# FFN opening schedule and PSUM bank pairing, full-height low-part query product in the attention scores, and relocation of the lambda dot products and of one norm statistic

A Trainium2 kernel in Tile, reviewed for correctness before it was run.

## The reference

~~~python
import math
import jax
import jax.numpy as jnp
from jax import lax
import numpy as np
D_MODEL = 1024
BATCH = 1
SEQ = 128
DEPTH = 2
DEC_BATCH = 1
DEC_SEQ = 512
PAST_LEN = 128
GRID_W = 64
POOL_WINDOWS = (2, 4, 8, 16)
POOL_GROUPS = 4
POOL_CH = D_MODEL // 16
POOL_WIDTH = POOL_GROUPS * POOL_CH
FNET_HEADS = 4
FNET_CH = D_MODEL // 16
FNET_WIDTH = FNET_HEADS * FNET_CH
ATTN_HEADS = 4
QK_DIM = D_MODEL // 16
V_DIM = 2 * QK_DIM
Q_WIDTH = ATTN_HEADS * 2 * QK_DIM
ATTN_WIDTH = ATTN_HEADS * V_DIM
IN_WIDTH = POOL_WIDTH + FNET_WIDTH + 2 * Q_WIDTH + ATTN_WIDTH
MIX_WIDTH = POOL_WIDTH + FNET_WIDTH + ATTN_WIDTH
IN_SPLITS = (POOL_WIDTH, POOL_WIDTH + FNET_WIDTH, POOL_WIDTH + FNET_WIDTH + Q_WIDTH, POOL_WIDTH + FNET_WIDTH + 2 * Q_WIDTH)
D_FF = 2816
N_MOD = 9
ROPE_BASE = 10000.0
ROPE_AXIS_DIM = QK_DIM // 2
Q_BLOCK = 128
ATTN_SCALE = QK_DIM ** -0.5
EPS = 1e-6
kernel_name = 'hybrid_pool_fourier_diffattn_prefix_step'
def rmsnorm(x, g):
    xf = x.astype(jnp.float32)
    y = xf * lax.rsqrt(jnp.mean(xf * xf, axis=-1, keepdims=True) + EPS)
    return (y * g.astype(jnp.float32)).astype(x.dtype)
def adaln_params(cond, ada_w, ada_b):
    m = jax.nn.silu(cond) @ ada_w + ada_b
    return m.reshape(cond.shape[:-1] + (N_MOD, D_MODEL))
def mod_norm(x, g, mod, s):
    return rmsnorm(x, g) * (1 + mod[..., 3 * s + 1, :]) + mod[..., 3 * s, :]
def swiglu(h, wi, wo):
    a, b = jnp.split(h @ wi, 2, axis=-1)
    return (jax.nn.silu(a) * b) @ wo
def multiscale_pool(p, pool_w, pool_scale):
    B, L, _ = p.shape
    pf = p.reshape(B, L, POOL_GROUPS, POOL_CH).astype(jnp.float32)
    cs = jnp.concatenate([jnp.zeros_like(pf[:, :1]), jnp.cumsum(pf, axis=1)], axis=1)
    t = np.arange(L)
    outs = []
    for g, w in enumerate(POOL_WINDOWS):
        lo = np.clip(t - w // 2, 0, L)
        hi = np.clip(t + w // 2, 0, L)
        cnt = (hi - lo).astype(np.float32)
        mean = (cs[:, hi, g] - cs[:, lo, g]) / cnt[None, :, None]
        outs.append(mean - pf[:, :, g])
    d = jnp.stack(outs, axis=2).astype(p.dtype)
    y = jnp.einsum('blgc,gcd->blgd', d, pool_w).reshape(B, L, POOL_WIDTH)
    return y * pool_scale
def fourier_mix(f, fnet_w):
    B, L, _ = f.shape
    fg = f.reshape(B, L, FNET_HEADS, FNET_CH).astype(jnp.float32)
    z = jnp.fft.fft2(fg, axes=(1, 3), norm='ortho').real.astype(f.dtype)
    return jnp.einsum('blgc,gcd->blgd', z, fnet_w).reshape(B, L, FNET_WIDTH)
def axial_rope_tables(L):
    rows = L // GRID_W
    row = jnp.repeat(jnp.arange(rows, dtype=jnp.float32), GRID_W)
    col = jnp.tile(jnp.arange(GRID_W, dtype=jnp.float32), rows)
    inv = 1.0 / (ROPE_BASE ** (jnp.arange(0, ROPE_AXIS_DIM, 2, dtype=jnp.float32) / ROPE_AXIS_DIM))
    ang_r = row[:, None] * inv[None, :]
    ang_c = col[:, None] * inv[None, :]
    return (jnp.cos(ang_r), jnp.sin(ang_r), jnp.cos(ang_c), jnp.sin(ang_c))
def _rotate(x, cos, sin):
    cos = cos[:, None, None, :]
    sin = sin[:, None, None, :]
    x1, x2 = jnp.split(x, 2, axis=-1)
    return jnp.concatenate([x1 * cos - x2 * sin, x2 * cos + x1 * sin], axis=-1)
def apply_axial_rope(x, tables):
    cos_r, sin_r, cos_c, sin_c = tables
    xf = x.astype(jnp.float32)
    xr = _rotate(xf[..., :ROPE_AXIS_DIM], cos_r, sin_r)
    xc = _rotate(xf[..., ROPE_AXIS_DIM:], cos_c, sin_c)
    return jnp.concatenate([xr, xc], axis=-1).astype(x.dtype)
def diff_attention(q, k, v, lam):
    B, Lq = q.shape[0], q.shape[1]
    nb = Lq // Q_BLOCK
    qb = jnp.moveaxis(q.reshape((B, nb, Q_BLOCK) + q.shape[2:]), 1, 0)
    def one_block(qblk):
        s = jnp.einsum('bqhcd,bkhcd->bchqk', qblk, k, preferred_element_type=jnp.float32) * ATTN_SCALE
        p = jax.nn.softmax(s, axis=-1)
        w = p[:, 0] - lam * p[:, 1]
        return jnp.einsum('bhqk,bkhd->bqhd', w.astype(v.dtype), v)
    o = lax.map(one_block, qb)
    return jnp.moveaxis(o, 0, 1).reshape((B, Lq) + v.shape[2:])
def token_mix(h, ctx_k, ctx_v, lam, lam_init, w_in, w_out, q_norm_g, k_norm_g, attn_out_g, pool_w, pool_scale, fnet_w):
    B, L, _ = h.shape
    u = h @ w_in
    p, f, q, k, v = jnp.split(u, IN_SPLITS, axis=-1)
    q = rmsnorm(q.reshape(B, L, ATTN_HEADS, 2, QK_DIM), q_norm_g)
    k = rmsnorm(k.reshape(B, L, ATTN_HEADS, 2, QK_DIM), k_norm_g)
    v = v.reshape(B, L, ATTN_HEADS, V_DIM)
    if ctx_k is None:
        o = diff_attention(q, k, v, lam)
    else:
        tables = axial_rope_tables(L)
        q = apply_axial_rope(q, tables)
        k = apply_axial_rope(k, tables)
        ck = ctx_k.reshape(ctx_k.shape[:3] + (2, QK_DIM)).astype(k.dtype)
        k_all = jnp.concatenate([ck, k], axis=1)
        v_all = jnp.concatenate([ctx_v.astype(v.dtype), v], axis=1)
        o = diff_attention(q, k_all, v_all, lam)
    o = rmsnorm(o, attn_out_g) * (1.0 - lam_init)
    mixed = jnp.concatenate([multiscale_pool(p, pool_w, pool_scale), fourier_mix(f, fnet_w), o.reshape(B, L, ATTN_WIDTH)], axis=-1)
    return mixed @ w_out, k.reshape(B, L, ATTN_HEADS, 2 * QK_DIM), v
def trunk_layer(x, mod, ctx_k, ctx_v, lam, lam_init, norm_g, ffn1_wi, ffn1_wo, ffn2_wi, ffn2_wo, w_in, w_out, q_norm_g, k_norm_g, attn_out_g, pool_w, pool_scale, fnet_w):
    h = mod_norm(x, norm_g[0], mod, 0)
    x = x + 0.5 * mod[..., 2, :] * swiglu(h, ffn1_wi, ffn1_wo)
    h = mod_norm(x, norm_g[1], mod, 1)
    y, k, v = token_mix(h, ctx_k, ctx_v, lam, lam_init, w_in, w_out, q_norm_g, k_norm_g, attn_out_g, pool_w, pool_scale, fnet_w)
    x = x + mod[..., 5, :] * y
    h = mod_norm(x, norm_g[2], mod, 2)
    x = x + 0.5 * mod[..., 8, :] * swiglu(h, ffn2_wi, ffn2_wo)
    return x, k, v
def setup_inputs(seed: int = 0) -> dict:
    key = jax.random.key(seed)
    ks = jax.random.split(key, 25)
    def nrm(i, shape, s):
        return jax.random.normal(ks[i], shape, jnp.float32) * s
    return {
        'x_prompt': nrm(0, (BATCH, SEQ, D_MODEL), 1.0),
        'x_sample': nrm(1, (DEC_BATCH, DEC_SEQ, D_MODEL), 1.0),
        'cache_k': nrm(2, (DEC_BATCH, DEPTH, PAST_LEN, ATTN_HEADS, 2 * QK_DIM), 1.0),
        'cache_v': nrm(3, (DEC_BATCH, DEPTH, PAST_LEN, ATTN_HEADS, V_DIM), 1.0),
        'c': nrm(4, (DEC_BATCH, D_MODEL), 1.0),
        'c_ctx': nrm(5, (D_MODEL,), 1.0),
        'norm_g': 1.0 + nrm(6, (DEPTH, 3, D_MODEL), 0.1),
        'ada_w': nrm(7, (DEPTH, D_MODEL, N_MOD * D_MODEL), 0.5 * D_MODEL ** -0.5),
        'ada_b': nrm(8, (DEPTH, N_MOD * D_MODEL), 0.02),
        'ffn1_wi': nrm(9, (DEPTH, D_MODEL, 2 * D_FF), D_MODEL ** -0.5),
        'ffn1_wo': nrm(10, (DEPTH, D_FF, D_MODEL), D_FF ** -0.5),
        'ffn2_wi': nrm(11, (DEPTH, D_MODEL, 2 * D_FF), D_MODEL ** -0.5),
        'ffn2_wo': nrm(12, (DEPTH, D_FF, D_MODEL), D_FF ** -0.5),
        'w_in': nrm(13, (DEPTH, D_MODEL, IN_WIDTH), D_MODEL ** -0.5),
        'w_out': nrm(14, (DEPTH, MIX_WIDTH, D_MODEL), MIX_WIDTH ** -0.5),
        'q_norm_g': 1.0 + nrm(15, (DEPTH, QK_DIM), 0.1),
        'k_norm_g': 1.0 + nrm(16, (DEPTH, QK_DIM), 0.1),
        'lam_q1': nrm(17, (DEPTH, QK_DIM), 0.1),
        'lam_k1': nrm(18, (DEPTH, QK_DIM), 0.1),
        'lam_q2': nrm(19, (DEPTH, QK_DIM), 0.1),
        'lam_k2': nrm(20, (DEPTH, QK_DIM), 0.1),
        'attn_out_g': 1.0 + nrm(21, (DEPTH, V_DIM), 0.1),
        'pool_w': nrm(22, (DEPTH, POOL_GROUPS, POOL_CH, POOL_CH), POOL_CH ** -0.5),
        'pool_scale': 1.0 + nrm(23, (DEPTH, POOL_WIDTH), 0.1),
        'fnet_w': nrm(24, (DEPTH, FNET_HEADS, FNET_CH, FNET_CH), FNET_CH ** -0.5),
    }
def reference(x_prompt, x_sample, cache_k, cache_v, c, c_ctx, norm_g, ada_w, ada_b, ffn1_wi, ffn1_wo, ffn2_wi, ffn2_wo, w_in, w_out, q_norm_g, k_norm_g, lam_q1, lam_k1, lam_q2, lam_k2, attn_out_g, pool_w, pool_scale, fnet_w):
    xp = x_prompt
    xs = x_sample
    ks_new = []
    vs_new = []
    for l in range(DEPTH):
        lam_init = 0.8 - 0.6 * math.exp(-0.3 * l)
        lam = (jnp.exp(jnp.sum(lam_q1[l].astype(jnp.float32) * lam_k1[l].astype(jnp.float32)))
               - jnp.exp(jnp.sum(lam_q2[l].astype(jnp.float32) * lam_k2[l].astype(jnp.float32))) + lam_init)
        lw = (norm_g[l], ffn1_wi[l], ffn1_wo[l], ffn2_wi[l], ffn2_wo[l], w_in[l], w_out[l],
              q_norm_g[l], k_norm_g[l], attn_out_g[l], pool_w[l], pool_scale[l], fnet_w[l])
        mod_ctx = adaln_params(c_ctx, ada_w[l], ada_b[l])
        mod_lat = adaln_params(c, ada_w[l], ada_b[l])[:, None]
        xp, k_l, v_l = trunk_layer(xp, mod_ctx, None, None, lam, lam_init, *lw)
        ks_new.append(k_l)
        vs_new.append(v_l)
        xs, _, _ = trunk_layer(xs, mod_lat, cache_k[:, l], cache_v[:, l], lam, lam_init, *lw)
    new_cache_k = jnp.stack(ks_new, axis=1)
    new_cache_v = jnp.stack(vs_new, axis=1)
    return (xp, xs, new_cache_k, new_cache_v)
_drawn_inputs = setup_inputs
def setup_inputs(seed=0):
    import zlib
    import numpy as np
    out = dict(_drawn_inputs(seed))
    spreads = {}
    factors = {'q_norm_g': 5.733,
     'lam_q1': 8.0,
     'lam_k1': 7.757,
     'lam_q2': 2.868,
     'lam_k2': 8.0,
     'attn_out_g': 2.683,
     'pool_scale': 2.994}
    for name, (base, spread) in spreads.items():
        noise = np.random.default_rng([zlib.crc32(name.encode()), seed]).standard_normal(out[name].shape)
        drawn = base * np.exp(spread * noise) if base else spread * noise
        out[name] = jnp.asarray(drawn.astype(out[name].dtype))
    for name, factor in factors.items():
        out[name] = (out[name] * factor).astype(out[name].dtype)
    return out
~~~

## The kernel before

This version passed the check below.

Parts that the change does not touch are left out, as marked.

~~~python
import math
from collections import deque
import numpy as np
import concourse.bass as bass
import concourse.tile as tile
from concourse import mybir
from concourse.masks import make_identity
F32 = mybir.dt.float32
F32R = mybir.dt.float32r
I32 = mybir.dt.int32
AF = mybir.ActivationFunctionType
ALU = mybir.AluOpType
AX = mybir.AxisListType
D = 1024
L = 2
NLAT = 512
NCTX = 128
NT = NLAT + NCTX
DFF = 2816
NFF = DFF // 128
KD = D // 128
EPS = 1e-6
FFG = (4, 2, 4, 4, 4, 4)
FIRST = 4
SLOT = 2048
NSLOT = 8
USE = {
# ... lines 28 to 31 left out
PADW = 672
ADA_AT = (1, 5)
ON_POOL = (
# ... lines 35 to 37 left out
NORM_KS = ((), (), (), ((0, 1), ()), ((2, 3), ()), ((4, 5), ()), ((6, 7), ()), ((), (0, 1)))
# ... lines 39 to 44 left out
MIX, FFN = Geo(256, 128), Geo(320, 80)
CH = (slice(0, 64), slice(64, 128))
QV, VV, INV = 0, 1280, 2816
FFU = 2 * NFF + sum(g * KD // 8 for g in FFG)
MXU = 12 + 4 + 2 + 6
LAYER_U = 2 * FFU + MXU
class Conv:
    def __init__(self, key, units, src, prep=None, frees=(), n=512, early=False):
        self.key, self.units, self.src, self.prep, self.frees, self.n = key, units, src, prep, frees, n
        self.early, self.at = early, None
class Kernel:
    def __init__(self, tc, A):
        self.tc, self.nc, self.A = tc, tc.nc, A
    def slot(self, shape, dtype, name):
        i = self.freeslots.popleft()
        t = self.pool.tile(shape, dtype, name=name, tag=f"s{i}")
# ... lines 61 to 63 left out
    def big(self, b):
        t = [self.pool.tile([128, n, NT], F32R, name="av", tag=f"big{b}{n}") for n in (6, 2)]
        return lambda i: t[i // 6][:, i % 6, :]
    def psum(self, name="ps"):
        return self.pp.tile([128, 2, 512], F32, name=name, tag="ps")
# ... lines 69 to 153 left out
    def w_dma(self):
        while self.loads and self.rawfree and self.loads[0] not in self.raws:
            u, i = self.loads.popleft(), self.rawfree.popleft()
            if i < 5:
                tag = f"raw{i}" if i < 3 else f"ada{4 - i}"
                raw = self.rawp.tile([128, 1024], F32, name="raw", tag=tag, bufs=1)[:]
# ... lines 160 to 164 left out
            self.raws[u] = (i, raw, self.now)
    def w_split(self, force=False):
        nc = self.nc
        if not self.convs:
# ... lines 169 to 229 left out
    def more_raws(self, ids):
# ... lines 231 to 233 left out
        if 5 in ids:
            self.sc_lent = True
            self.scraw = self.pool.tile([128, 2, 1024], F32, name="scraw", tag="sc")
# ... lines 237 to 271 left out
    def ada_load(self):
        while self.ada_todo and self.ada_free and not self.ada_stop:
# ... lines 274 to 276 left out
            if buf == "sc":
                t = self.pool.tile([128, 2, 1024], F32, name="ada", tag="sc")
                self.nc.sync.dma_start(out=t[:], in_=src.rearrange("n p k -> p n k"))
                w = [t[:, i, :] for i in range(2)]
            else:
                w = []
                for i, (pool, tag) in enumerate(((self.rawp, "ada0"), (self.pool, "big12"))):
                    t = pool.tile([128, 1024], F32, name="ada", tag=tag, bufs=1)
# ... lines 285 to 287 left out
    def ada_burst(self, pairs):
# ... lines 289 to 300 left out
        row = self.sp.tile([128, 128], F32, name="arow", tag="arow", bufs=1)
# ... lines 302 to 337 left out
    def ada_tick(self):
        self.ada_rest()
        if self.sc_lent and not any(i in self.rawon or self.raw_busy(i) for i in (5, 6)):
            self.sc_lent = False
            self.ada_free.append("sc")
        if self.ada_two and "two" not in self.ada_free and not any(r[3] == "two" for r in self.ada_raw):
# ... lines 344 to 357 left out
    def mm3(self, out, w, x, start, stop):
        mm = self.nc.tensor.matmul
        mm(out, w[0], x[0], start=start, stop=False)
        mm(out, w[0], x[1], start=False, stop=False)
        mm(out, w[1], x[0], start=False, stop=stop)
    def rsqrt(self, v, y, a):
        nc = self.nc
# ... lines 365 to 372 left out
    def rsqrt_pool(self, v, y, a):
        nc = self.nc
        nc.gpsimd.tensor_scalar(
            out=y.bitcast(I32), in0=v.bitcast(I32), scalar1=-0.5, scalar2=float(0x5F3759DF),
            op0=ALU.mult, op1=ALU.add,
        )
        for _ in range(3):
            nc.gpsimd.tensor_tensor(a, y, y, op=ALU.mult)
            nc.gpsimd.tensor_tensor(a, a, v, op=ALU.mult)
            nc.gpsimd.tensor_scalar(out=a, in0=a, scalar1=-0.5, scalar2=1.5, op0=ALU.mult, op1=ALU.add)
            nc.gpsimd.tensor_tensor(y, a, y, op=ALU.mult)
    def split_store(self, hi, lo, src, scale=None):
        nc = self.nc
        if scale is None:
            nc.scalar.activation(hi, src, AF.Copy)
            nc.vector.tensor_tensor(lo, src, hi.bitcast(F32), op=ALU.subtract)
        else:
            nc.scalar.activation(hi, src, AF.Identity, scale=scale)
            nc.vector.scalar_tensor_tensor(
                out=lo, in0=src, scalar=scale, in1=hi.bitcast(F32), op0=ALU.mult, op1=ALU.subtract
            )
    def ntile(self, name, n):
        self.nturn[name] ^= 1
        o = 384 * self.nturn[name]
        return self.nb[name][:, o : o + n]
    def sq_acc(self, g, d, eng=None):
        nc = self.nc
        xd = self.x[:, d, slice(*self.geo.half[g])]
        if d == 0:
            self.acc_live += 1
            self.acc[g] = self.ntile("acc", self.geo.n[g])
            nc.scalar.activation(self.acc[g], xd, AF.Square)
        else:
            sq = self.ntile("sq", self.geo.n[g])
            nc.scalar.activation(sq, xd, AF.Square)
            eng = eng or (nc.vector if self.geo is FFN and g == 0 and d > 4 else nc.gpsimd)
            eng.tensor_tensor(self.acc[g], sq, self.acc[g], op=ALU.add)
    def norm_ss(self, g):
# ... lines 411 to 414 left out
        for c in range(n):
            nc.tensor.matmul(
                ps[:m, 0, c : c + 1], self.acc[g][:, c * m : c * m + m], self.ones, start=True, stop=True,
            )
        v, y, a = (self.sp.tile([128, 4], F32, name=nm, tag=nm)[:m, :n] for nm in ("nv", "ny", "na"))
# ... lines 420 to 425 left out
    def norm_bc(self, g):
# ... lines 427 to 429 left out
        for c in range(w // m):
            nc.tensor.matmul(
                ps[:, 0, c * m : c * m + m], self.rtok[g][:, c : c + 1].to_broadcast([m, 128]),
                self.ident[:m, :m], start=True, stop=True,
            )
        y = self.ntile("y", w)
        nc.scalar.copy(y, ps[:, 0, :w])
        self.rstd[g] = y
# ... lines 438 to 452 left out
    def new_h(self):
        self.h = [
            [self.pool.tile([128, 4, NT], F32R, name=f"h{i}{j}", tag=f"H{2 * i + j}") for j in range(2)]
# ... lines 456 to 459 left out
    def norm_lo(self, l, s, g, k, t, pieces):
        o = self.geo.half[g][0]
        for c0, c1, cond in pieces:
            hi, lo = (self.hk(i, k)[:, c0:c1] for i in range(2))
            self.nc.vector.scalar_tensor_tensor(
                out=lo, in0=t[:, c0 - o : c1 - o], scalar=self.mod(l, 3 * s, k, cond),
                in1=hi.bitcast(F32), op0=ALU.add, op1=ALU.subtract,
            )
    def norm_ks(self, l, s, g, ks, piece=0):
        t, p = None, self.geo.pieces[g][piece : piece + 1]
        for k in ks:
            u = self.norm_scaled(l, s, g, k, self.ntile("t", self.geo.n[g]), p)
            self.norm_shift(l, s, g, k, u, self.hk(0, k)[:, slice(*self.geo.half[g])], p)
            if t is not None:
# ... lines 474 to 477 left out
    def hf_tile(self, g):
        if g:
            t = self.pool.tile([128, 3, 1280], F32, name="hf", tag="big16")
            self.hf[1] = [t[:, i, :] for i in range(2)]
            self.x4 = t[:, 2, :]
        else:
            self.hf[0] = [
                self.pool.tile([128, 1280], F32, name="hf", tag=f"big{i}2")[:] for i in range(2)
# ... lines 486 to 491 left out
    def xop(self, name, tag):
        t = self.pool.tile([128, 2, 1280], F32R, name=name, tag=tag)
# ... lines 494 to 496 left out
    def x_lo(self, name, src):
        hi, lo = self.X[name]
        self.nc.vector.tensor_tensor(lo, src, hi.bitcast(F32), op=ALU.subtract)
    def hf_second(self, l, s, step):
        nc = self.nc
        if step == 0:
            self.norm_ss(1)
        elif step == 1:
            self.norm_bc(1)
# ... lines 506 to 554 left out
    def down(self, l, s, pieces, nxt, get, free, ahead, rest=None):
# ... lines 556 to 559 left out
        for g in (1, 0):
            pss = {}
            for d, ks in self.late(n, ahead) if g else [(d, range(n)) for d in range(KD)]:
# ... lines 563 to 583 left out
                if g == 0:
                    if nxt is not None and nxt[1] == 1:
                        if d == 1:
                            self.ada_second(False)
                            while self.ada_raw or self.ada_todo:
                                self.now += 2
# ... lines 590 to 594 left out
                            self.new_h()
                            self.norm_ss(1)
                        elif d == 2:
                            self.norm_bc(1)
# ... lines 599 to 629 left out
    def prod(self, key, x, out, start):
        mm = self.nc.tensor.matmul
        _, w0, w1 = self.block(key)
        x0, x1 = self.X[x]
        for i, (w, v) in enumerate(((w0, x0), (w1, x0), (w0, x1))):
            for k in range(4):
                mm(
                    out, w[:, k * 128 : k * 128 + 128], v[:, k * 320 : k * 320 + 320],
                    start=start and i == k == 0, stop=i == 2 and k == 3, skip_group_check=not start,
                )
        self.block_free(key)
    def ffn(self, l, s, gate, nxt):
# ... lines 642 to 646 left out
        half = [slice(*self.geo.half[g]) for g in range(2)]
        tt, add, sub, mul = nc.vector.tensor_tensor, ALU.add, ALU.subtract, ALU.mult
        def av(n):
            aps = []
            for tag, m in [(f"s{vslots[0]}", 3), (f"s{vslots[1]}", 3), ("big02", 2), ("big12", 2)]:
                if len(aps) < 2 * n:
                    t = self.pool.tile([128, m, NT], F32R, name="av", tag=tag)
# ... lines 654 to 656 left out
        def end(n=2):
            for _ in range(min(n, len(ends))):
                ends.pop(0)()
        def gated(p, g):
            h = half[g]
            tt(p["b"][:, h], p["a"][:, h], p["b"][:, h] if g == 0 or p["early"] else p["D"], op=mul)
        def finish(p, pair):
# ... lines 664 to 668 left out
            ends.append(lambda: tt(lo, b, hi.bitcast(F32), op=sub))
        def banks(p, names):
            t = self.psum()
            for i, n in enumerate(names):
                p[n] = t[:, i, :320]
        def step(p, name, now=None, pump=99):
# ... lines 675 to 692 left out
            else:
                if name == "A11":
                    nc.scalar.activation(p["a"][:, half[0]], bank, AF.Silu)
                tt(p["b"][:, half[0]], bank, p["b"][:, half[0]], op=sub if p["neg"] else add)
                p["neg"] = False
            if now is not None:
                now()
# ... lines 700 to 704 left out
        def new(j):
            a, b = (self.tp.tile([128, PADW], F32, name=n, tag="t" + n)[:, :NT] for n in "ab")
            return {"j": j, "neg": True, "early": j < FIRST, "a": a, "b": b}
        def first():
            self.hold = True
            ps = [new(0), new(1)] + [{"j": j, "neg": True, "early": True} for j in (2, 3)]
            for p, ab in zip(ps[2:], (("y", "t"), ("acc", "sq"))):
                p["a"], p["b"] = (self.nb[n][:, :NT] for n in ab)
            def st(name, j, now=None, pump=0):
                if name == "S2":
                    banks(ps[j], "DC")
                elif name in ("S1", "S6"):
                    banks(ps[j], "A" if name == "S1" else "E")
                step(ps[j], name, now, pump)
            def last(name, j):
                st(name, j, lambda: finish(ps[j], pairs[j]))
            for j in range(2):
                st("S2", j)
                if self.hooks:
                    self.hooks.pop(0)()
                    self.pump(n=2)
            b1 = self.hf[1]
            tt(self.x4, b1[1], b1[0], op=sub)
            self.x_hi("X4", self.x4)
            if self.rtok[0] is None:
                self.norm_ss(0)
            self.prep((f, "S5", 2))
            self.prep((f, "S5", 3))
            self.x_lo("X4", self.x4)
            self.pump(n=4)
            st("S2", 2)
            self.norm_bc(0)
            self.hf_tile(0)
            b2 = self.hf[0]
            self.hf_ks(l, s, 0, range(4, 8))
            self.xop("B22", "H1")
            self.x_hi("B22", b2[1])
            self.prep((f, "S1", 0))
            st("A22", 0)
            st("S2", 3)
            self.hf_ks(l, s, 0, range(4))
            for j in range(1, FIRST):
                st("A22", j)
            self.x_lo("B22", b2[1])
            self.wcap = 6
            assert self.wslots <= 6
            vslots.extend(self.freeslots.popleft() for _ in range(2))
            x1, x3 = (
                self.pool.tile([128, 1280], F32, name="x13", tag=f"s{vslots[i]}")[:] for i in range(2)
            )
            P = self.pool.tile([128, 3, 1280], F32R, name="P", tag="big06")
            self.X["X3"] = (P[:, 0, :], P[:, 1, :])
            self.xop("X1", "H0")
            self.pump(n=2)
            tt(x3, b2[0], b2[1], op=sub)
            self.x_hi("X3", x3)
            tt(x1, b1[0], b2[1], op=add)
            (nc.gpsimd if "X7" in ON_POOL[f != (0, 0)] else nc.vector).tensor_tensor(b2[1], b1[1], b2[1], op=add)
            self.x_hi("X1", x1)
            self.x_lo("X3", x3)
            st("S5", 0)
            self.x_lo("X1", x1)
            (nc.gpsimd if "X6" in ON_POOL[f != (0, 0)] else nc.vector).tensor_tensor(b2[0], b1[0], b2[0], op=add)
            self.prep((f, "S1", 1))
            st("S5", 1)
            Q = self.pool.tile([128, 3, 1280], F32R, name="Q", tag="big16")
# ... lines 771 to 779 left out
            self.x_hi("X6", b2[0])
            self.ada_second(True)
            pairs = av(FFG[0])
            if l == s == 0:
# ... lines 784 to 810 left out
            self.pump()
            st("S7", 3)
            if l == s == 0:
                self.ada_tick()
            end()
            last("S6", 3)
            self.pump()
            end()
            self.hold = False
            self.pump()
            if self.ada_todo or s == 0:
                self.less_raws((4, 5, 6))
                self.ada_stop = False
            return pairs
        j0 = 0
        for gi, gn in enumerate(FFG):
            pairs = first() if gi == 0 else None
            for j in range(FIRST if gi == 0 else j0, j0 + gn):
                p = new(j)
                if s and j == NFF - 2:
                    self.ada_stop = True
                banks(p, "DC")
                banks(p, "AE")
                step(p, "S2")
                end(1)
                step(p, "S5")
                end()
                step(p, "A22")
                self.ada_tick()
                step(p, "A11")
                step(p, "S1")
                if l == s == 0:
                    self.ada_tick()
                step(p, "S6")
                if pairs is None:
                    pairs = av(gn)
                step(p, "S7", lambda: finish(p, pairs[j - j0]))
            end()
            pieces = [self.cut(p) for p in pairs]
            n = len(pieces)
            per = 4 // n
            def get(d):
                _, hi, lo = self.block((f, "D", (gi, d // per)))
                o = d % per * n * 128
# ... lines 855 to 860 left out
            else:
                if s == 0:
                    self.less_raws((3,))
                else:
                    self.ada_second(False)
                    while self.ada_raw:
                        self.now += 4
# ... lines 868 to 875 left out
    def mix_consts(self, l):
        nc, A = self.nc, self.A
        t = self.pool.tile([128, 2048], F32, name="mixc", tag="sc")
# ... lines 879 to 884 left out
        for i in (1, 0):
            nc.sync.dma_start(out=self.rope[i], in_=A["cs"])
            for j in range(2):
                g = self.gqk[:, 2 * i + j, :].unsqueeze(1).to_broadcast([128, 4, 64])
                nc.gpsimd.tensor_tensor(self.rope[i][:, j], self.rope[i][:, j], g, op=ALU.mult)
        nc.sync.dma_start(out=self.fblk, in_=A["fblk"][l].rearrange("t p n -> p t n"))
        self.c64 = self.tp.tile([128, PADW], F32, name="c64", tag="tb")[:, :256].rearrange("p (t n) -> p t n", t=2)
# ... lines 892 to 894 left out
    def fourier_consts(self, cw):
# ... lines 896 to 898 left out
        for ct in range(2):
            for j in range(2):
                nc.tensor.matmul(
                    ps[:, ct, j * 128 : (j + 1) * 128], self.c64[:, j, :], self.fblk[:, ct, :],
                    start=True, stop=True,
                )
        nc.scalar.copy(self.cw, ps[:, :, :256])
    def pool_windows(self, pp, inv):
        nc = self.nc
        steps = []
        def add(out, a, b, op):
            steps.append(lambda: nc.gpsimd.tensor_tensor(out(), a(), b(), op=op))
        for i in range(2):
            p = pp[i]
            bufs = {}
            def buf(n, bufs=bufs):
                if n not in bufs:
                    bufs[n] = self.tp.tile([128, PADW], F32, name="win", tag="tb")
# ... lines 917 to 933 left out
            add(
                lambda p=p: p[:, 8:664], lambda buf=buf: buf(1)[:, 8:664], lambda p=p: p[:, 8:664],
                ALU.subtract,
            )
        return steps
    def qk_chain(self, ps, t, i, hp, out):
        nc = self.nc
        f3 = lambda ap: ap.rearrange("p (h d) -> p h d", d=64)
        src, o3 = f3(ps), f3(out)
        sq = self.ntile("sq", 256)
        nc.scalar.activation(sq, ps, AF.Square)
        if t < 4:
            t1 = self.ntile("t", 256)
            t2 = self.ntile("sq", 256)
            cos = self.rope[i][:, 0, t, :].unsqueeze(1).to_broadcast([128, 4, 64])
            nc.vector.tensor_tensor(f3(t1), src, cos, op=ALU.mult)
# ... lines 950 to 959 left out
    def qk_scale(self, i, hp, ts, ahead=2):
# ... lines 961 to 963 left out
        c = 1.0 / 64 if i else 1.0
        (nc.vector if ahead == 1 else nc.gpsimd).tensor_scalar(
            out=v, in0=v, scalar1=c, scalar2=64 * c * EPS, op0=ALU.mult, op1=ALU.add
        )
        a = self.sp.tile([128, 5, 4], F32, name="sa", tag="sqa", bufs=1)[:, n, :]
# ... lines 969 to 971 left out
        r = self.sp.tile([128, 5, 4], F32, name="sr", tag="sqr", bufs=1)[:, n, :]
# ... lines 973 to 982 left out
        self.defer.append((self.tick + 2, scale))
    def flush(self, ps, every=False):
        nc = self.nc
        self.tick += 1
# ... lines 987 to 1002 left out
    def k_store(self, todo, ps):
        nc = self.nc
        ops = [
            (c, dst, ps[CH[c], j, hs])
            for j, (hp, t, _) in enumerate(todo) for c in range(2) for hs, dst in self.kdst(hp, c, t + 1)
        ]
        for c, dst, src in ops:
            nc.scalar.activation(dst[CH[c]], src, AF.Copy)
        for c, dst, src in ops:
            nc.vector.tensor_tensor(dst[CH[1 - c]], src, dst[CH[c]].bitcast(F32), op=ALU.subtract)
    def kdst(self, hp, c, j):
        both = slice(0, 2)
# ... lines 1015 to 1029 left out
    def seg_tile(self, ps, w, t):
        mm = self.nc.tensor.matmul
        self.now += 2
        for k in range(KD):
            wk = w[k // 4][:, :, k % 4, :]
            h0, h1 = (self.hk(i, k)[:, t * 128 : t * 128 + 128] for i in range(2))
            mm(ps[:, 0, :256], h0, wk[:, 0, :], start=(k == 0), stop=False)
            mm(ps[:, 0, :256], h1, wk[:, 0, :], start=False, stop=False)
            mm(ps[:, 0, :256], h0, wk[:, 1, :], start=False, stop=(k == KD - 1))
    def table(self, func):
        self.nc.scalar.activation(self.junk, self.ones, func)
# ... lines 1041 to 1061 left out
    def kqv_start(self, l, hp):
        nc, A = self.nc, self.A
        t = self.pool.tile([128, 6 * NT], F32, name="kqv", tag=f"big{hp}6")
        self.kqv.append(t)
        cols = slice(hp * 256, hp * 256 + 256)
        nc.sync.dma_start(out=self.vt(hp, 0), in_=A["cv"][l][:, cols])
        ck = self.tp.tile([128, PADW], F32, name="ck", tag="ta")[:, :256]
        nc.sync.dma_start(out=ck, in_=A["ck"][l][:, cols])
        nc.sync.dma_start(out=t[:, INV : INV + PADW], in_=A["inv"][hp])
        return ck
    def q_T(self, ps, hp, t, h):
        q = self.kqv[hp][:, QV + t * 256 + h * 128 : QV + t * 256 + h * 128 + 128]
        self.nc.tensor.transpose(ps[:, 0, 384:512], q, self.ident[:])
        self.qps = ps[:, 0, 384:512]
    def q_hi(self):
        for c in range(2):
            for o in (CH[c], CH[1 - c]):
                self.nc.scalar.activation(self.qs[o, c, :], self.qps[CH[c]], AF.Copy)
    def q_lo(self):
        for c in range(2):
            r = CH[c]
            self.nc.vector.tensor_tensor(
                self.qs[r, 2, :], self.qps[r], self.qs[r, c, :].bitcast(F32), op=ALU.subtract
            )
    def scores(self, n, hp, t, h):
        nc = self.nc
        mm = nc.tensor.matmul
        nk = 640 if t < 4 else 128
        wid = nk // 2 if t < 4 else 128
        ss = []
        for c in range(2):
            ps = self.psum("sc")
            k = self.keys(hp, c, h, t)
            r = CH[c]
            for g in range(nk // wid):
                kg = k[:, g * wid : (g + 1) * wid]
                mm(ps[:, g, :wid], self.qs[:, c, :], kg, start=True, stop=False)
                mm(ps[:, g, :wid], self.qs[r, 2, :], kg[r], start=False, stop=True)
            ss.append(ps[:, : nk // wid, :wid])
        self.ssps = ps
        if self.fin and self.fin[0][0] < n - 2:
            self.out_T(ps)
        return ss
    def softmax(self, n, hp, t, h, ss, sums):
        nc = self.nc
        nk = 640 if t < 4 else 128
        wid = nk // 2 if t < 4 else 128
        hh = 2 * hp + h
        mx = self.sp.tile([128, 2], F32, name="mx", tag="mx")
        nb = self.sp.tile([128, 2], F32, name="nb", tag="nb")
        rq = self.rq[:, t, 2 * hh : 2 * hh + 2]
        P = [self.att[2 * (n % 2) + c][:, :nk] for c in range(2)]
        for c in range(2):
            k = slice(c, c + 1)
            nc.vector.tensor_reduce(mx[:, k], ss[c], axis=AX.XY, op=ALU.max)
            nc.vector.scalar_tensor_tensor(
                out=nb[:, k], in0=mx[:, k], scalar=-1.0, in1=rq[:, k], op0=ALU.mult, op1=ALU.mult
            )
            nc.scalar.activation(
                P[c].rearrange("p (g n) -> p g n", n=wid), ss[c], AF.Exp, bias=nb[:, k],
                scale=rq[:, k], accum_out=sums[:, k],
            )
        return P
    def difference(self, P, sums):
        nc = self.nc
        rec = self.sp.tile([128, 1], F32, name="rec", tag="rec")
        nc.vector.reciprocal(rec[:], sums[:, 1:2])
        nr = self.sp.tile([128, 1], F32, name="nr", tag="nr")
# ... lines 1130 to 1152 left out
    def values(self, n, hp, t, h, ps):
# ... lines 1154 to 1162 left out
        if h == 0:
            self.oS = self.ntile("acc", 256)
            self.oss = self.sp.tile([128, 4], F32, name="oss", tag="ss")[:, :2]
        nc.scalar.copy(self.oS[:, h * 128 : h * 128 + 128], ps[:, 1, 256:384])
        junk = self.ntile("t", 128)
        nc.scalar.activation(junk, ps[:, 1, 256:384], AF.Square, accum_out=self.oss[:, h : h + 1])
    def out_norm(self, n, hp, t, s0):
        nc = self.nc
        f3 = lambda ap: ap.rearrange("p (h d) -> p h d", d=128)
        e, v, a, r = (self.sp.tile([128, 4], F32, name=nm, tag=nm)[:, :2] for nm in ("oe", "ov", "oa", "or"))
        nc.gpsimd.tensor_tensor(e, s0, s0, op=ALU.mult)
        nc.gpsimd.tensor_scalar(out=e, in0=e, scalar1=128 * EPS, scalar2=None, op0=ALU.mult)
        nc.gpsimd.tensor_tensor(v, self.oss, e, op=ALU.add)
        nc.gpsimd.tensor_scalar(out=v, in0=v, scalar1=1.0 / 128, scalar2=None, op0=ALU.mult)
        self.rsqrt_pool(v, r, a)
        on = self.ntile("y", 256)
        nc.gpsimd.tensor_tensor(f3(on), f3(self.oS), r.unsqueeze(2).to_broadcast([128, 2, 128]), op=ALU.mult)
        self.fin.append((n, hp, t, on))
    def out_T(self, ps):
# ... lines 1182 to 1185 left out
    def out_store(self):
        while self.outs:
            ps, hp, t = self.outs.popleft()
            if hp == 1 and len(self.mixa) == 1:
                m = self.pool.tile([128, 4, NT], F32R, name="mixa1", tag="H0")
# ... lines 1191 to 1193 left out
    def mixing(self, l, nxt):
# ... lines 1195 to 1199 left out
        self.kb = [self.pool.tile([128, 2 * NT], F32R, name="kb", tag=f"big{c}2") for c in range(2)]
        self.kx = [
            self.rawp.tile([128, 1024], F32R, name="kx", tag=f"ada{i}", bufs=1) for i in range(2)
        ]
        cks = self.cks
        self.ssq = [self.sp.tile([128, 5, 4], F32, name=f"ssq{i}", tag=f"ssq{i}", bufs=1) for i in range(2)]
# ... lines 1206 to 1211 left out
        self.qk_scale(1, 0, (4,))
        self.norm_ss(0)
        self.qk_tile(k[1], 2, 1, 0)
        self.pump()
# ... lines 1216 to 1294 left out
        def p_unit(i, g):
            if g == 1:
                p = self.tp.tile([128, PADW], F32, name="pp", tag="ta")
                nc.gpsimd.memset(p[:, 0:8], 0.0)
                nc.gpsimd.memset(p[:, 520:536], 0.0)
                nc.gpsimd.memset(p[:, 664:672], 0.0)
                st.setdefault("pp", []).append(p)
            else:
# ... lines 1303 to 1314 left out
            if i == 1:
                self.small.extend(self.pool_windows(st["pp"], [t[:, INV : INV + PADW] for t in self.kqv]))
                st["ct"] = []
                for j in range(2):
                    t = self.pool.tile([128, 2560], F32, name=f"dft{j}", tag=f"H{1 + j}")
# ... lines 1320 to 1323 left out
        def g_unit(t0):
# ... lines 1325 to 1328 left out
            for t in ts:
                for c in range(2):
                    f = st["fT"][:, c, NLAT:] if t == 4 else st["fT"][:, c, t // 2 + t % 2 * 256 :][:, :255:2]
                    nc.tensor.matmul(
                        ps[:, t - t0, c * 256 : c * 256 + 256], f, self.cw[:, c, :], start=True, stop=True
                    )
            if t0 < 4:
# ... lines 1336 to 1343 left out
        def y_unit(c):
# ... lines 1345 to 1361 left out
            nc.vector.tensor_tensor(y[:, :256], ps[:, 0, :256], y[:, 256:512], op=ALU.add)
            nc.vector.tensor_tensor(y[:, 256:512], ps[:, 0, :256], y[:, 256:512], op=ALU.subtract)
            self.split_store(*pair(2 + c), y)
            self.unslot(slot)
# ... lines 1366 to 1368 left out
        def pool_unit():
            while self.small:
                self.small.popleft()()
            for i in range(2):
                ps = self.psum("py")
                pp = st["pp"][i]
                nc.tensor.matmul(ps[:, 0, :], self.pblk[:, i, :], pp[:, 8:520], start=True, stop=True)
                nc.tensor.matmul(ps[:, 1, :128], self.pblk[:, i, :], pp[:, 536:664], start=True, stop=True)
                hi, lo = pair(i)
                flat = ps[:].rearrange("p a b -> p (a b)")[:, :NT]
# ... lines 1379 to 1403 left out
        for n in range(len(steps) + 1):
            if n < len(steps):
                hp, t, h = steps[n]
                if h == 0:
                    state[hp, t] = self.sp.tile([128, 4], F32, name="sums", tag="sums")
# ... lines 1409 to 1442 left out
        pieces = [self.cut(pair(m)) for m in (2, 3, 0, 1)] + heads(1)
        its, done = [], []
        def get(d):
            while 8 * len(its) < 6 * d + 6:
                its.append(self.w_get())
            def w(k):
                u, c = divmod(6 * d + k, 8)
                return tuple(its[u][1][:, i, c * 128 : c * 128 + 128] for i in range(2))
            return w
        def free(d):
            while 8 * len(done) + 8 <= 6 * d + 6:
                done.append(self.w_free(its[len(done)]))
        self.more_raws((3, 4, 5, 6))
        self.down(l, 5, pieces, nxt, get, free, 0, rest)
    def consts(self):
        nc, A, cp = self.nc, self.A, self.cp
        scT = self.sp.tile([128, KD, 2], F32, name="scT", tag="scT", bufs=1)
        nc.sync.dma_start(out=scT[:], in_=A["ccT"])
        self.scP = cp.tile([128, KD, 32], F32, name="scP")
        nc.gpsimd.memset(self.scP[:], 0.0)
        nc.scalar.activation(self.scP[:, :, :2], scT[:], AF.Silu)
        self.qs = cp.tile([128, 3, 128], F32R, name="qs")
        self.ones = cp.tile([128, 2], F32, name="ones")
        nc.gpsimd.memset(self.ones[:], 1.0)
        self.ones, self.junk = self.ones[:, :1], self.ones[:, 1:]
        self.ident = cp.tile([128, 128], F32, name="ident")
        make_identity(nc, self.ident)
        self.modv, self.adab, self.ng, self.psc = [], [], [], []
        for l in range(L):
            for lst, src, nm, shape in (
                (self.modv, None, "modv", [128, 72, 2]),
                (self.adab, "adab", "adab", [128, 72]), (self.ng, "ng", "ng", [128, 3, KD]),
                (self.psc, "psc", "psc", [128, 2]),
            ):
                t = cp.tile(shape, F32, name=f"{nm}{l}")
                if src:
                    nc.scalar.dma_start(out=t[:], in_=A[src][l])
                lst.append(t)
    def consts2(self):
        nc, A, cp = self.nc, self.A, self.cp
        self.rq = cp.tile([128, 5, 8], F32, name="rq")
        gao = cp.tile([128, L], F32, name="gao")
        self.gao = [gao[:, l : l + 1] for l in range(L)]
        nc.sync.dma_start(out=gao[:], in_=A["gao"])
        self.lam = self.pool.tile([128, L, 4, 64], F32, name="lam", tag="big06")
        nc.sync.dma_start(out=self.lam[:], in_=A["lam"].partition_broadcast(128))
        self.lsum = cp.tile([128, L, 2], F32, name="lsum")
        self.nlams = cp.tile([128, L], F32, name="nlam")
    def lam_dots(self):
        nc = self.nc
        pr = self.cp.tile([128, 64], F32, name="pr")
        for l in range(L):
            for j in range(2):
                nc.vector.scalar_tensor_tensor(
                    out=pr[:], in0=self.lam[:, l, 2 * j, :], scalar=1.0, in1=self.lam[:, l, 2 * j + 1, :],
                    op0=ALU.mult, op1=ALU.mult, accum_out=self.lsum[:, l, j : j + 1],
                )
    def lam_exp(self, l):
        nc = self.nc
        init = 0.8 - 0.6 * math.exp(-0.3 * l)
        nc.scalar.activation(self.lsum[:, l, :], self.lsum[:, l, :], AF.Exp)
        nc.vector.scalar_tensor_tensor(
            out=self.nlams[:, l : l + 1], in0=self.lsum[:, l, 1:2], scalar=-init, in1=self.lsum[:, l, 0:1],
            op0=ALU.add, op1=ALU.subtract,
        )
        nc.vector.tensor_scalar(
            out=self.gao[l], in0=self.gao[l], scalar1=1.0 - init, scalar2=None, op0=ALU.mult
        )
    def start(self):
        nc, A = self.nc, self.A
        self.x = self.pool.tile([128, KD, NT], F32, name="x", tag="x")
        ada = {}
        def ada_in(n):
            i, t = self.slot([128, 2, 1024], F32, "ada")
            nc.sync.dma_start(out=t[:], in_=A["adat"][0, n : n + 2].rearrange("n p k -> p n k"))
            ada[n] = i, [t[:, j, :] for j in range(2)]
# ... lines 1519 to 1523 left out
        def burst(d):
            ns = (8 + d, d)
            self.ada_burst([(0, n, ada[n][1]) for n in ns])
            for n in ns:
                self.unslot(ada.pop(n)[0])
        x_in(0)
        x_in(1)
# ... lines 1531 to 1538 left out
        self.w_dma()
        self.consts2()
        self.ada_load()
        self.geo = FFN
        for d in range(KD):
            for g in (1, 0):
                self.sq_acc(g, d, nc.vector)
        burst(0)
        self.ada_rest()
        self.norm_ss(1)
        burst(2)
        self.ada_rest()
        self.hf_second(0, 0, 1)
        self.wcap = 8
        self.now += 2
        self.pump(n=1)
        self.hf_second(0, 0, 2)
        self.hf_second(0, 0, 3)
        self.now += 2
        self.pump(n=3)
        self.x_lo("B11", self.hf[1][0])
        def more(d):
            burst(d)
            self.ada_rest()
            self.hf_ks(0, 0, 1, (d, d + 1))
        self.hooks = [lambda d=d: more(d) for d in (4, 6)]
        self.lam_dots()
    def run(self):
        nc, A, tc = self.nc, self.A, self.tc
        self.stream()
        self.wcap = 8
        self.freeslots = deque(range(NSLOT))
        self.acc, self.rstd, self.rtok = [None, None], [None, None], [None, None]
        self.ada_todo = deque((0, 8 * s + d) for s in (2, 4, 3, 5, 7, 6, 8) for d in range(0, 8, 2))
        self.ada_raw, self.ada_half = deque(), None
        self.modset, self.acc_live = set(), 0
        self.ada_stop = self.sc_lent = self.ada_two = False
        self.ada_free, self.hooks = deque(["sc"]), []
        with (
            tc.tile_pool(name="cp", bufs=1) as self.cp,
            tc.tile_pool(name="pool", bufs=1) as self.pool,
            tc.tile_pool(name="rawp", bufs=1) as self.rawp,
            tc.tile_pool(name="tp", bufs=2) as self.tp,
            tc.tile_pool(name="sp", bufs=4) as self.sp,
            tc.tile_pool(name="pp", bufs=4, space=bass.MemoryType.PSUM) as self.pp,
            tc.manual_schedule(),
        ):
            self.nb = {n: self.cp.tile([128, 768], F32, name=n) for n in ("acc", "sq", "t", "y")}
# ... lines 1587 to 1597 left out
def pack(inp):
# ... lines 1599 to 1608 left out
    m["gao"] = a["attn_out_g"].T
    m["lam"] = np.stack([a["lam_q1"], a["lam_k1"], a["lam_q2"], a["lam_k2"]], 1)
    m["ck"] = a["cache_k"][0].reshape(L, 128, 512)
    m["cv"] = a["cache_v"][0].reshape(L, 128, 512)
# ... lines 1613 to 1662 left out
    colp = np.tile(np.arange(64, dtype=f), rows)
# ... lines 1664 to 1689 left out
_OUTS = {"yt": (D, NT), "nk": (L, NCTX, 512), "nv": (L, NCTX, 512)}
def kernel(**inputs):
    import concourse.bacc as bacc
    from concourse.bass_utils import run_bass_kernel_spmd
    arrays = pack(inputs)
    nc = bacc.Bacc("TRN2", target_bir_lowering=False, num_devices=1, dynamic_dma_scratch_size=1024)
    A = {}
    for name, v in arrays.items():
        A[name] = nc.dram_tensor(f"in_{name}", v.shape, F32, kind="ExternalInput").ap()
    for name, shape in _OUTS.items():
        A[name] = nc.dram_tensor(f"out_{name}", shape, F32, kind="ExternalOutput").ap()
# ... lines 1701 to 1711 left out
~~~

## The change

The change shortens the start of the kernel and evens out the FFN and attention phases. The lambda dot products leave the start-up path: they become a third hook inside the first FFN group, with a shared norm buffer as scratch instead of a dedicated tile, and the norm statistic of token half 0 is issued earlier. The steady FFN loop pairs its PSUM banks as C/E and D/A, so one pair comes free before S7. The low part of q gets one zero-padded slice per component, so both score products contract over all 128 partitions with the same key operand.

~~~diff
--- before.py
+++ after.py
@@ -745,8 +745,10 @@
             self.hf_ks(l, s, 0, range(4))
             for j in range(1, FIRST):
                 st("A22", j)
             self.x_lo("B22", b2[1])
+            if self.hooks:
+                self.hooks.pop(0)()
             self.wcap = 6
             assert self.wslots <= 6
             vslots.extend(self.freeslots.popleft() for _ in range(2))
             x1, x3 = (
@@ -828,10 +830,10 @@
             for j in range(FIRST if gi == 0 else j0, j0 + gn):
                 p = new(j)
                 if s and j == NFF - 2:
                     self.ada_stop = True
-                banks(p, "DC")
-                banks(p, "AE")
+                banks(p, "CE")
+                banks(p, "DA")
                 step(p, "S2")
                 end(1)
                 step(p, "S5")
                 end()
@@ -1080,9 +1082,9 @@
     def q_lo(self):
         for c in range(2):
             r = CH[c]
             self.nc.vector.tensor_tensor(
-                self.qs[r, 2, :], self.qps[r], self.qs[r, c, :].bitcast(F32), op=ALU.subtract
+                self.qs[r, 2 + c, :], self.qps[r], self.qs[r, c, :].bitcast(F32), op=ALU.subtract
             )
     def scores(self, n, hp, t, h):
         nc = self.nc
         mm = nc.tensor.matmul
@@ -1091,13 +1093,12 @@
         ss = []
         for c in range(2):
             ps = self.psum("sc")
             k = self.keys(hp, c, h, t)
-            r = CH[c]
             for g in range(nk // wid):
                 kg = k[:, g * wid : (g + 1) * wid]
                 mm(ps[:, g, :wid], self.qs[:, c, :], kg, start=True, stop=False)
-                mm(ps[:, g, :wid], self.qs[r, 2, :], kg[r], start=False, stop=True)
+                mm(ps[:, g, :wid], self.qs[:, 2 + c, :], kg, start=False, stop=True)
             ss.append(ps[:, : nk // wid, :wid])
         self.ssps = ps
         if self.fin and self.fin[0][0] < n - 2:
             self.out_T(ps)
@@ -1460,9 +1461,10 @@
         nc.sync.dma_start(out=scT[:], in_=A["ccT"])
         self.scP = cp.tile([128, KD, 32], F32, name="scP")
         nc.gpsimd.memset(self.scP[:], 0.0)
         nc.scalar.activation(self.scP[:, :, :2], scT[:], AF.Silu)
-        self.qs = cp.tile([128, 3, 128], F32R, name="qs")
+        self.qs = cp.tile([128, 4, 128], F32R, name="qs")
+        nc.gpsimd.memset(self.qs[:, 2:, :].bitcast(F32), 0.0)
         self.ones = cp.tile([128, 2], F32, name="ones")
         nc.gpsimd.memset(self.ones[:], 1.0)
         self.ones, self.junk = self.ones[:, :1], self.ones[:, 1:]
         self.ident = cp.tile([128, 128], F32, name="ident")
@@ -1489,13 +1491,13 @@
         self.lsum = cp.tile([128, L, 2], F32, name="lsum")
         self.nlams = cp.tile([128, L], F32, name="nlam")
     def lam_dots(self):
         nc = self.nc
-        pr = self.cp.tile([128, 64], F32, name="pr")
+        pr = self.ntile("t", 64)
         for l in range(L):
             for j in range(2):
                 nc.vector.scalar_tensor_tensor(
-                    out=pr[:], in0=self.lam[:, l, 2 * j, :], scalar=1.0, in1=self.lam[:, l, 2 * j + 1, :],
+                    out=pr, in0=self.lam[:, l, 2 * j, :], scalar=1.0, in1=self.lam[:, l, 2 * j + 1, :],
                     op0=ALU.mult, op1=ALU.mult, accum_out=self.lsum[:, l, j : j + 1],
                 )
     def lam_exp(self, l):
         nc = self.nc
@@ -1556,14 +1558,14 @@
         self.hf_second(0, 0, 3)
         self.now += 2
         self.pump(n=3)
         self.x_lo("B11", self.hf[1][0])
+        self.norm_ss(0)
         def more(d):
             burst(d)
             self.ada_rest()
             self.hf_ks(0, 0, 1, (d, d + 1))
-        self.hooks = [lambda d=d: more(d) for d in (4, 6)]
-        self.lam_dots()
+        self.hooks = [lambda d=d: more(d) for d in (4, 6)] + [self.lam_dots]
     def run(self):
         nc, A, tc = self.nc, self.A, self.tc
         self.stream()
         self.wcap = 8
~~~

## The check

The check is the build for the chip, then a run in the instruction-level simulator with its race detector on. The run must end, and the outputs must be finite and agree with the reference within bounds. The ways it can end:

A. it passes
B. a data race: two accesses to the same memory (SBUF, PSUM or DRAM) that nothing orders, a PSUM bank conflict among them
C. a semaphore race: a wait that different increments can meet, or an increment or clear that is not ordered with a wait and can change what the wait sees
D. deadlock or hang: instructions wait on each other for ever, whether the build finds the cycle, the simulator stops, or the run times out
E. NaN or inf turns up in an output or on the way
F. wrong values: finite, but they differ from the reference by more than the check allows
G. a read of memory that was never written or still holds another tile's data, or an access out of bounds
H. the build refuses the kernel: no space, an operand or instruction that the hardware rules do not allow, or a check of the builder such as low-precision accumulation
I. the chip stops the program with an error

## The review, before the run

**Score products.** `q_hi` fills both partition halves of `qs[:, c, :]`. The keys hold the high part on `CH[c]` and the low part on `CH[1 - c]` (`k_store`). The old second product was `qlo·khi` on rows `r`.
- The new product reads `qs[:, 2 + c, :]` over 128 rows. Rows `CH[c]` come from `q_lo`; the other rows come from the one memset of `qs[:, 2:, :]`.
- `q_lo` writes only `qs[r, 2 + c, :]` with `r = CH[c]`, so the zero rows stay zero for every head and layer. The sum is unchanged.
- The first product already reads all of `kg`, so no new key bytes are read.
- Residual doubt: the memset writes F32R storage through `bitcast(F32)`, which a builder check might dislike. `qs` grows by 512 B per partition while `pr` returns 256 B, so space is slightly tighter.

**Bank pairing.** The accumulation pairs appear to be S2+A22 in D, S5+A11 in C, S1+S7 in A, and S6 in E.
- Each name is still its own 2 KiB bank (`t[:, i, :320]`). The Trainium skill's PSUM page says a starting matmul clears written-bits only in its own bank, so no partial sum is lost.
- S2 now first writes the second tile requested, which is harmless because a slot is taken at first write. Two tiles per `p` against four slots is as before, and C/E ends sooner. `first()` keeps its own D/C, A, E allocation.

**Earlier `norm_ss(0)`.** All `sq_acc` calls precede it. `if self.rtok[0] is None` then skips the second call. Its small tiles have four buffers, and no other norm intervenes before `norm_bc(0)`.

**Hook count.** There are three hooks. Two pops occur in `for j in range(2)` and the third at the new site. Later calls find the list empty. `self.lam` sits in `big06`, and `P` takes that tag only after the hook, so the source data is intact.

**Scratch of `lam_dots`: least trusted.** `pr` was a private tile and is now `self.ntile("t", 64)`, columns 0:64 or 384:448 of `nb["t"]`. In `first()`, pair j=2 has no tile of its own: `zip(ps[2:], (("y", "t"), ("acc", "sq")))` makes `ps[2]["b"] = nb["t"][:, :640]`. Both candidate ranges lie inside those 640 columns.

The question is whether that `b` is live at the hook. Before it, the code has run `st("S2", 2)` and, in `for j in range(1, FIRST)`, `st("A22", 2)`.
- The operands are plain Strassen: M2 = S2·B11, M4 = A22·X4, C21 = M2+M4 and C22 = M1−M2+M3+M6.
- A22 accumulates over M2 in D, so M2 must be copied to SBUF at S2. The later `tt(p["b"][:, half[0]], bank, p["b"][:, half[0]], op=sub if p["neg"] else add)` consumes an earlier value in `b[half0]`, which fits M2, later with M5 added.
- For early pairs `gated` reads `p["b"][:, h]` instead of `p["D"]` for g=1. So C21 is copied into `b[half1]`, naturally at A22.

Assuming halves of 0:320 and 320:640, offset 0 destroys 64 columns of M2 and offset 384 destroys 64 columns of C21. The survivor is the last lambda product, identical on every partition and of size about 0.2.

Tile tracks `nb["t"]`, so the accesses are ordered and everything is written and finite. There is no race and no NaN, only wrong data. It affects at least 64 tokens by 128 of 2816 hidden channels in the first FFN of layer 0, and then flows through attention and the DFT into other tokens. The three-term F32R splits suggest a check far tighter than that.

The body of `step` is partly unseen. A pass would need `b` of j=2 to be unwritten in the struck range until S5. At the old call site, before `first()`, the same scratch would have been safe.

Chances: A 20%, B 1%, C 1%, D 3%, E 1%, F 66%, G 2%, H 5%, I 1%.

Forecast: F

## The result

The version gave wrong values.

~~~text
output 0 (1, 128, 1024): relative error 1.533e-06 (under 2e-2 is asked for); farthest at (0, 119, 367): 0.41206061840057373 for 0.41208600997924805
output 1 (1, 512, 1024): relative error 2.811e-02 (under 2e-2 is asked for); farthest at (0, 342, 501): 1.8833341598510742 for 2.704735279083252
output 2 (1, 2, 128, 4, 128): relative error 8.629e-07 (under 2e-2 is asked for); farthest at (0, 1, 25, 2, 69): -0.8087236285209656 for -0.8087171316146851
output 3 (1, 2, 128, 4, 128): relative error 8.678e-07 (under 2e-2 is asked for); farthest at (0, 1, 123, 0, 39): -3.6528470516204834 for -3.652853012084961
~~~

## The repair

A later version passed the same check. Against the failing version:

~~~diff
--- before.py
+++ after.py
@@ -1486,19 +1486,19 @@
         gao = cp.tile([128, L], F32, name="gao")
         self.gao = [gao[:, l : l + 1] for l in range(L)]
         nc.sync.dma_start(out=gao[:], in_=A["gao"])
         self.lam = self.pool.tile([128, L, 4, 64], F32, name="lam", tag="big06")
         nc.sync.dma_start(out=self.lam[:], in_=A["lam"].partition_broadcast(128))
         self.lsum = cp.tile([128, L, 2], F32, name="lsum")
         self.nlams = cp.tile([128, L], F32, name="nlam")
     def lam_dots(self):
         nc = self.nc
-        pr = self.ntile("t", 64)
+        pr = self.sp.tile([128, 128], F32, name="pr", tag="arow", bufs=1)[:, :64]
         for l in range(L):
             for j in range(2):
                 nc.vector.scalar_tensor_tensor(
                     out=pr, in0=self.lam[:, l, 2 * j, :], scalar=1.0, in1=self.lam[:, l, 2 * j + 1, :],
                     op0=ALU.mult, op1=ALU.mult, accum_out=self.lsum[:, l, j : j + 1],
                 )
     def lam_exp(self, l):
         nc = self.nc
         init = 0.8 - 0.6 * math.exp(-0.3 * l)
~~~

## Why

**The fault.** `lam_dots` takes its scratch from a buffer that is lent out at the moment the hook runs. Three lines of the change make this together: `pr = self.ntile("t", 64)`, `self.hooks = [lambda d=d: more(d) for d in (4, 6)] + [self.lam_dots]` and the new `self.hooks.pop(0)()` after `self.x_lo("B22", b2[1])`.

**The owner.** `ntile` is a toggle with no record of who holds the buffer. It returns columns 0:64 or 384:448 of `nb["t"]`. In `first()`, the line `zip(ps[2:], (("y", "t"), ("acc", "sq")))` gives pair j=2 the whole `nb["t"][:, :640]` as its `b`. Both ranges lie inside it.

**Order of events, in code order, on the first call of `first()`.**
- The first two hooks are popped in `for j in range(2)`.
- `st("S2", 2)` and then, in `for j in range(1, FIRST)`, `st("A22", 2)` run.
- The third hook runs `lam_dots`. Its four `scalar_tensor_tensor` instructions each write the 64 columns of `pr`; the last product stays there.
- Later steps read `b`: `tt(p["b"][:, half[0]], bank, p["b"][:, half[0]], ...)`, and `gated`, which reads `p["b"][:, h]` for an early pair in both halves.

So 64 columns of one 128-channel block of the first FFN of layer 0 hold lambda products in place of a partial result. The bytes are written and finite. `nb["t"]` is one long-lived tile, so there is no earlier tile's data to detect, and the accesses are ordered. Only the comparison of values can object.

**Fit with the message.** The context tokens sit behind column `NLAT` = 512, as `st["fT"][:, c, NLAT:] if t == 4` shows. Both possible ranges end below 512, and 0:64 still does when carried 320 columns on into the other half, so only sample tokens are struck. In the reference, the prompt stream never reads the sample stream. Outputs 0, 2 and 3, which come from the prompt, agree to about 1e-6. Output 1, the sample, is off by 2.811e-02 against a limit of 2e-2. The lambda values themselves must be right, since a wrong one would also spoil the prompt's attention.

**The repair.** One line changes: `pr = self.sp.tile([128, 128], F32, name="pr", tag="arow", bufs=1)[:, :64]`. The scratch is now a pool tile on the `arow` tag, the slot that `ada_burst` uses for `row`. It has an owner and a release, so it waits for the earlier tile of that tag and overlaps no pair's `b`. This cures the fault, since the live data is no longer overwritten. It also adds no space, because `arow` already had a 128-column tile.

Everything else in the change stays as it was and passes: the four-slice `qs`, the full-height second product, the C/E and D/A pairing, the earlier `norm_ss(0)`, and the hook itself. The later hook is harmless with a separate scratch. Keeping `ntile("t", 64)` at the old call site, before `first()`, should also be safe, but this was not run.

**Not settled.** The turn of `nturn["t"]` depends on lines left out, so the struck range may be 0:64 or 384:448. Which partial result sat there rests on the unseen part of `step`.

## On a chip

Yes, it would do harm. The vector engine would overwrite the live columns in the same ordered place and the sample output would be wrong with no error raised. This rests on the code alone; no chip run is shown.

## The review in hindsight

The review was right about the place and the letter. The deciding step was to ask who else holds `nb["t"]` at the new hook. It found `ps[2]["b"] = nb["t"][:, :640]`, saw that both `ntile` offsets fall inside, and placed `st("S2", 2)` and `st("A22", 2)` before the hook with the readers after it.

One flaw is real: "The three-term F32R splits suggest a check far tighter than that." The limit was 2e-2 and the run missed it by a factor of only about 1.4, so the forecast had less room than that sentence claimed. Nothing printed gave the bound, and the size of the damage was not estimated against one.

The review also had the means for a sharper prediction and did not use them. Both ranges lie below `NLAT` = 512, and 0:64 still does when carried 320 columns on into the other half, so the code already showed that the prompt output and both caches would stay clean and only the sample output would be wrong.

## What to carry to other kernels

When a private scratch tile is replaced by a shared rotating buffer, list every loan of that buffer, including slices taken directly from it past the rotation helper. When the same change also moves the call, check those loans at the new call site, between the loan's first write and its last read. Ordered accesses inside one long-lived tile raise no race and no stale-read error, so when the overwriting data is finite, a run may reveal the overwrite only through a comparison of values.
